# A change to a kernel

A Trainium2 kernel in raw Bass. Each change is traced through the code before it is run; then its result is given, and at the end why.

## The inputs

From the reference program:

~~~python
D_MODEL = 1024
BATCH = 1
SEQ = 256
DEPTH = 1
CHUNK = 64
Q_BLOCK = 128
N_MEM = 256
EPS = 1e-6
HG_HEADS = 4
HG_DK = 128
HG_DV = 128
HG_WIDTH = HG_HEADS * HG_DK
FOX_HEADS = 8
FOX_DH = 64
FOX_WIDTH = FOX_HEADS * FOX_DH
MEM_HEADS = 4
MEM_DH = 128
MEM_WIDTH = MEM_HEADS * MEM_DH
N_BRANCH = 3
D_FF = 2816
CONV_W = 3
IN_SPLITS = (HG_WIDTH, HG_WIDTH, HG_WIDTH, HG_WIDTH,
             FOX_WIDTH, FOX_WIDTH, FOX_WIDTH, FOX_HEADS,
             MEM_WIDTH, N_BRANCH * D_MODEL)
IN_COLS = 4 * HG_WIDTH + 3 * FOX_WIDTH + FOX_HEADS + MEM_WIDTH + N_BRANCH * D_MODEL
HEAD_DIM = 64
N_DIFF_HEADS = (D_MODEL // 2) // (2 * HEAD_DIM)
N_DIL_HEADS = (D_MODEL // 2) // HEAD_DIM
DIFF_WIDTH = N_DIFF_HEADS * 2 * HEAD_DIM
DIL_WIDTH = N_DIL_HEADS * HEAD_DIM
MIX_WIDTH = DIFF_WIDTH + DIL_WIDTH
D_FF_2 = 256 * ((8 * D_MODEL // 3 + 255) // 256)
DILATED_CONFIGS = ((128, 1), (512, 4), (2048, 16))
NUM_BUCKETS = 32
MAX_DISTANCE = 2048
_drawn_inputs = setup_inputs
def setup_inputs(seed=0):
    out = dict(first_inputs(seed))
    for name, value in second_inputs(seed + 1).items():
        if name != "x":
            out[name + "_2"] = value
    return out
def setup_inputs(seed=0):
    import zlib
    import numpy as np
    out = dict(_drawn_inputs(seed))
    spreads = {}
    factors = {'norm_mix_g': 3.459,
     'norm_mem_g': 8.0,
     'hgrn_lb_logits': 8.0,
     'hgrn_norm_g': 6.749,
     'fox_f_bias': 3.678,
     'fox_q_norm_g': 8.0,
     'fox_k_norm_g': 8.0,
     'mem_q_norm_g': 8.0,
     'mem_k_norm_g': 8.0,
     'norm_ffn_g': 11.135,
     'ffn_conv_b': 15.35,
     'ffn1_norm_2': 10.194,
     'lambda_q1_2': 200.0,
     'lambda_k2_2': 200.0,
     'ffn2_norm_2': 30.248,
     'mix_norm_2': 8.0,
     'lambda_k1_2': 64.0,
     'lambda_q2_2': 3.655,
     'subln_gain_2': 64.0,
     'rel_bias_2': 24.784}
    for name, (base, spread) in spreads.items():
        noise = np.random.default_rng([zlib.crc32(name.encode()), seed]).standard_normal(out[name].shape)
        drawn = base * np.exp(spread * noise) if base else spread * noise
        out[name] = __import__('jax').numpy.asarray(drawn.astype(out[name].dtype))
    for name, factor in factors.items():
        out[name] = (out[name] * factor).astype(out[name].dtype)
    return out
~~~

## The kernel

This version passes the check below. Parts that the changes do not touch are left out, as marked.

~~~python
import concourse.bass as bass
from concourse import mybir
from concourse.alu_op_type import AluOpType as ALU
from contextlib import ExitStack
F32 = mybir.dt.float32
F32R = mybir.dt.float32r
U8 = mybir.dt.uint8
I32 = mybir.dt.int32
ACT = mybir.ActivationFunctionType
AXX = mybir.AxisListType.X
EPS = 1e-6
ROOT = 1024 ** -0.5
# ... lines 13 to 18 left out
GAINS = ("norm_mix_g", "norm_ffn_g", "ffn1_norm_2", "mix_norm_2", "ffn2_norm_2", "norm_mem_g")
EIGHT = tuple(range(8))
PIECES = (2, 3, 0, 1)
# ... lines 22 to 30 stand in the diff
    def take(self):
        self.n += 1
        return self.banks[(self.n - 1) % len(self.banks)]
class Tiles:
    def __init__(self):
        self.at, self.full, self.free = {}, [0] * 8, [0] * 8
    def take(self, key, b, full=True):
        before = self.free[b]
        self.full[b] += full
        self.free[b] += 1
        self.at[key] = (b, self.full[b], self.free[b])
        return before
# ... lines 43 to 58 left out
def cols(w, a, n=256):
    return w[0, :, a:a + n].rearrange("(k p) n -> p k n", p=128)
def block(w, r, nr, a, n):
    return w[0, r:r + nr, a:a + n].rearrange("(k p) n -> p k n", p=128)
def weight_plan(I):
    w_in, w_in2 = I["w_in"], I["w_in_2"]
    plan = []
# ... lines 66 to 73 left out
    plan += [(("mq", u), cols(w_in, 3592 + 256 * u)) for u in range(2)]
    branches = [[(("br", bi, u), block(I[name], 0, 512, 512 * u, 512)) for u in range(2)]
                for bi, name in enumerate(("w_br_hgrn", "w_br_fox", "w_br_mem"))]
    plan += branches[0][:1]
    plan += [(("mk", u), cols(I["mem_kv_w"], 256 * u)) for u in range(2)]
    plan += [(("mv", u), cols(I["mem_kv_w"], 512 + 256 * u)) for u in range(2)]
    plan += branches[0][1:] + branches[1] + branches[2]
# ... lines 81 to 89 stand in the diff
def v3(x):
    return x.rearrange("p (t n) -> p t n", t=2)
def heads(x, n):
    return x.rearrange("p (h d) -> p h d", h=n)
def build(nc, I, cf, cmask, conehot, out, scr_r, scr_f):
    ctx = ExitStack()
    with ctx:
        def sb(name, n, dt=F32, parts=128):
            return ctx.enter_context(nc.sbuf_tensor(name, [parts, n], dt))
        def sem(name):
            return ctx.enter_context(nc.semaphore(name))
# ... lines 101 to 104 left out
        hTh, hTl = sb("hTh", 2048, F32R), sb("hTl", 2048, F32R)
        X, Hn = sb("X", 2048), sb("Hn", 2048)
# ... lines 107 to 113 left out
        BIGT = sb("BIGT", 6144)
        HG = sb("HG", 5 * 1024)
        Am, Ax = sb("Am", 1024), sb("Ax", 512)
        Iv, Sg, Vt, Vm = sb("Iv", 1024), sb("Sg", 1024), sb("Vt", 1024), sb("Vm", 1024)
        yTh, yTl = sb("yTh", 1024, F32R), sb("yTl", 1024, F32R)
        P = [sb(f"P{i}", 512) for i in range(2)]
        PT = [sb(f"PT{i}", 512) for i in range(2)]
        sm = sb("sm", 640)
        RB, diag, ones = sb("RB", 256), sb("diag", 256), sb("ones", 128)
        FL, F2 = sb("FL", 384, parts=16), sb("F2", 256)
        bank = [ctx.enter_context(nc.psum_tensor(f"ps{i}", [128, 512], F32)) for i in range(8)]
# ... lines 125 to 134 left out
        ps_full = [sem(f"ps_full{b}") for b in range(8)]
# ... lines 136 to 139 left out
        a_seq, v_seq, p_seq = sem("a_seq"), sem("v_seq"), sem("p_seq")
# ... lines 141 to 153 left out
        guard, pv_done = sem("guard"), sem("pv_done")
        oa_sq, oa_sum, oa_done, sub_made = (sem(n) for n in ("oa_sq", "oa_sum", "oa_done", "sub_made"))
        mrg_fox, mrg_all, m_hi, m_lo_pool, m_lo_dve = (
            sem(n) for n in ("mrg_fox", "mrg_all", "m_hi", "m_lo_pool", "m_lo_dve"))
# ... lines 158 to 165 left out
        Q, K, G, E0, E1 = (HG[:, 1024 * j:1024 * j + 1024] for j in range(5))
        E = (E0, E1)
        Qf, Kf = (Q, Iv[:, :]), (K, Vm[:, :])
        Qa, KA = (BIGT[:, 4096:5120], E1), BIGT[:, 5120:6144]
        Qb, KB = (Q, G), K
# ... lines 171 to 176 stand in the diff
        scratch_p, scratch_v = (small(16), small(16)), (small(16), small(16))
        stat = [(small(4), small(2)) for _ in range(5)]
        mstat = (small(4), small(2))
# ... lines 180 to 194 left out
        plan = weight_plan(I)
        U = {key: i for i, (key, _) in enumerate(plan)}
        NU = len(plan)
        tiles = Tiles()
        at = tiles.at
        unit_end = {}
        turn_no = {}
        def full(key):
            return ps_full[at[key][0]], at[key][1]
        def free(key):
            return ps_free[at[key][0]], at[key][2]
        def emptied(key):
            return ps_free[at[key][0]], 1
        def raw_view(i):
            k, n = plan[i][1].shape[1], plan[i][1].shape[2]
            return raw[i % NR][:, 0:k * n].rearrange("p (k n) -> p k n", k=k)
        def width(i):
            return plan[i][1].shape[1] * plan[i][1].shape[2]
        def hT_at(k):
            return hTh[:, k * 256:k * 256 + 256], hTl[:, k * 256:k * 256 + 256]
        def yT_at(k):
# ... lines 216 to 226 stand in the diff
        def cuts(a, i):
            return ((0, 256), (256, 512)) if not a and i >= 8 else ((0, 128), (128, 384))
        def blocks(a, i):
            return [(0, 0), (0, 1), (1, 0), (1, 1)] if not a and i >= 8 else [(0, 0), (1, 0), (1, 1)]
        def attended(a):
            return (mn1, den1, 0) if a == 0 else (mnA, denA, 12)
# ... lines 233 to 245 left out
        def pe_program(pe):
            W, T = Banks(0, 1), Banks(2, 3, 4, 5)
            WF = Banks(0, 1, 6, 7)
            def take(key, b, filled=True):
                before = tiles.take(key, b, filled)
                if before:
                    pe.wait_ge(ps_free[b], before)
                return bank[b]
            def weights(i):
                pe.wait_ge(w_lo, i + 1)
            def three(o, lw, rw, ks, first, last, ready=None):
                (lh, ll), (rh, rl) = lw, rw
                for k in ks:
                    for j, (l, r) in enumerate(((lh, rh), (lh, rl), (ll, rh))):
                        if j == 0 and ready is not None and (k == ks[0] or k % 2 == 0):
                            pe.wait_ge(*ready(k))
                        ins = pe.matmul(o, l(k), r(k), start=first and k == ks[0] and j == 0,
                                        stop=last and k == ks[-1] and j == 2)
                return ins
# ... lines 265 to 267 left out
            def weight_right(i, n, o=0, w=None):
                s, w = i % NS, w or n
                return (lambda k: wh[s][:, k * n + o:k * n + o + w], lambda k: wl[s][:, k * n + o:k * n + o + w])
            def left(src, m):
# ... lines 272 to 293 stand in the diff
                b = T.take()
                t = take(key, b)
                if split:
                    turn_no[key] = len(turn_no) + 1
                for q in range(4):
                    k, m = 2 * p + q // 2, q % 2
                    ins = pe.transpose(t[:, q * 128:q * 128 + 128], src[:, m * n + k * 128:m * n + k * 128 + 128], ident)
                ins.then_inc(ps_full[b], 1)
            def norm_turn(k, p):
                pe.wait_ge(*x_ready(k, p))
                turn(("n", k, p), X, p, 1024)
            def norm_pair(key0, key1, k):
                keys = (key0, key1)
                bs = [[WF.take(), WF.take()] for _ in range(2)]
                for half, ks in enumerate(((4, 5, 6, 7), (0, 1, 2, 3))):
                    for j in range(2):
                        i = U[keys[j]]
                        for m in range(2):
# ... lines 312 to 317 left out
                            if half:
                                ins.then_inc(ps_full[b], 1)
# ... lines 320 to 324 left out
                        if half and j == 0:
# ... lines 326 to 333 left out
                            ins.then_inc(ps_full[b], 1)
# ... lines 335 to 337 left out
            pe.transpose(t[:, 0:48], grows[:, :], ident[0:48, 0:48]).then_inc(ps_full[at["gt"][0]], 1)
# ... lines 339 to 346 left out
            for j in range(2):
                b = T.take()
                t = take(("toep", j), b)
                pe.matmul(t[0:16, 0:384], rel[:, :], oneh[:, 384 * j:384 * j + 384], start=True,
                          stop=True).then_inc(ps_full[b], 1)
# ... lines 352 to 389 left out
            def cross_products():
# ... lines 391 to 396 left out
                ins.then_inc(ps_full[b], 1)
            def hgrn_out():
                for m in range(2):
# ... lines 400 to 411 left out
                    ins.then_inc(ps_full[6 + m], 1)
# ... lines 413 to 427 left out
            pe.matmul(t[:, 128:256], diag[:, 128:256], tri, start=False, stop=True).then_inc(ps_full[b], 1)
            def score_operands(a, i, m, n):
                if a == 0 and i >= 8:
                    kb, q, k = i - 8, G, Am
                elif a == 0:
                    kb, q, k = i // 2, Qf[i % 2], Kf[i % 2]
                elif MAPS2[i][0] == "dil":
                    h = MAPS2[i][1]
                    kb, q, k = h // 2, Qb[h % 2], KB
                else:
                    _, kb, j = MAPS2[i]
                    q, k = Qa[j], KA
                return q[:, kb * 256 + m * 128:kb * 256 + m * 128 + 128], k[:, kb * 256:kb * 256 + n]
            def scores(a, i):
                b = T.take()
                t = take(("s", a, i), b)
                if a == 0 and i < 8:
                    if i % 4 == 0:
                        pe.wait_ge(*free(("ht", "fq", i // 4)))
                        pe.wait_ge(*free(("ht", "fk", i // 4)))
                    if i == 0:
                        pe.wait_ge(fk_made, 2)
                    pe.wait_ge(fq_made, i + 1)
                elif a == 0:
# ... lines 452 to 461 stand in the diff
                    l, r = score_operands(a, i, m, z - x)
                    ins = pe.matmul(t[:, x:z], l, r, start=True, stop=True)
                ins.then_inc(ps_full[b], 1)
            def turns(a, i):
                b = T.take()
                t = take(("t", a, i), b)
                pe.wait_ge(*free(("s", a, i)))
                for j, (m, kb) in enumerate(blocks(a, i)):
                    o = cuts(a, i)[m][0] + kb * 128
                    ins = pe.transpose(t[:, j * 128:j * 128 + 128], P[i % 2][:, o:o + 128], ident)
                ins.then_inc(ps_full[b], 1)
            def values(a, i):
                if a == 0:
                    h = i if i < 8 else i - 8
                    n, v = (64, Vt) if i < 8 else (128, Vm)
                    at_v = lambda kb: v[:, kb * 512 + h * n:kb * 512 + h * n + n]
                    at_o = lambda m: bank[6 + m][:, h * n:h * n + n]
# ... lines 479 to 485 left out
                elif MAPS2[i][0] == "diff":
                    _, h, side = MAPS2[i]
                    ob = bank[OBANK["diff", h]]
                    at_v = lambda kb: Vt[:, kb * 512 + h * 128:kb * 512 + h * 128 + 128]
                    at_o = lambda m: ob[:, (2 * m + side) * 128:(2 * m + side) * 128 + 128]
                    if side == 0:
                        take(("do", h), OBANK["diff", h], False)
                        if h % 2 == 0:
                            pe.wait_ge(*free(("va", h // 2)))
                else:
                    h = MAPS2[i][1]
                    g, q = h // 4, h % 4
                    ob = bank[OBANK["dil", g]]
                    at_v = lambda kb: Vm[:, kb * 512 + h * 64:kb * 512 + h * 64 + 64]
                    at_o = lambda m: ob[:, m * 256 + q * 64:m * 256 + q * 64 + 64]
                    if q == 0:
                        take(("bo", g), OBANK["dil", g], False)
                        pe.wait_ge(*free(("vb", g)))
                pe.wait_ge(*free(("t", a, i)))
# ... lines 505 to 523 stand in the diff
                turn(("ht", name, u), src, u, 512, False)
            def branch(bi, u, half, src, ready=None):
                i, b = U["br", bi, u], W.take()
                t = take(("br", bi, u, half), b)
                if half == 0:
                    weights(i)
# ... lines 530 to 533 left out
                ins.then_inc(ps_full[b], 1)
# ... lines 535 to 594 left out
            def project(k, stretches):
                for n, u in enumerate(PIECES):
                    key = ("wo", k, u)
                    if n == 0:
# ... lines 599 to 606 stand in the diff
                                if ks[-1] == 7:
                                    ins.then_inc(ps_full[bs[m]], 1)
                        unit_end[i] = full(key + (1,))
                    else:
                        toks_out(key, W, yhT_at)
# ... lines 612 to 624 stand in the diff
                t = take(("acc", f, n), acc[n]) if j == 0 else bank[acc[n]]
                return three(t[:, :], (lambda k: yTh[:, o + k * 256 + m * 128:o + k * 256 + m * 128 + 128],
                                       lambda k: yTl[:, o + k * 256 + m * 128:o + k * 256 + m * 128 + 128]),
                             weight_right(i, 1024, nh * 512, 512), (0, 1), j == 0, j == 10)
            def down_begin(f, j):
                weights(U["down", f, j])
                pe.wait_ge(y_lo, 11 * f + j + 1)
            def ffn(f, k, k_next):
# ... lines 633 to 650 left out
                for n in (2, 3, 0, 1) if k_next is not None else (2, 0, 3, 1):
                    down_part(f, 10, n).then_inc(ps_full[acc[n]], 1)
                    if k_next is not None and n == 0:
                        T.n = 0
                        norm_turn(k_next, 2)
                        norm_turn(k_next, 3)
                    if k_next is None:
                        tiles.take(("fin", n), WF.take(), False)
                unit_end[U["down", f, 10]] = full(("acc", f, 1))
# ... lines 660 to 706 stand in the diff
            hi_next = [0]
            def hi_to(i):
                while hi_next[0] <= min(i, NU - 1):
# ... lines 710 to 712 left out
                    if j >= NS:
                        act.wait_ge(*unit_end[j - NS])
                    act.wait_ge(raw_in[j % NR], 16 * (j // NR + 1))
                    act.activation(wh[j % NS][:, 0:n], raw[j % NR][:, 0:n], ACT.Copy).then_inc(w_hi, 1)
            def begin(key, ahead=2):
                hi_to(U[key] + ahead)
# ... lines 719 to 728 left out
            def squares(k, half, ready=()):
                for m in range(2):
                    if ready:
                        act.wait_ge(*ready[m])
                    before = 4 * k + 2 * (1 - half) + m - 2
                    if before >= 0:
                        act.wait_ge(sq_made, before + 1)
                    act.activation(E0[:, m * 512:m * 512 + 512], X[:, m * 1024 + half * 512:m * 1024 + half * 512 + 512],
                                   ACT.Square, scale=ROOT, accum_out=stat[k][0][:, 2 * half + m:2 * half + m + 1]).then_inc(sq_made, 1)
            def toks_scaled(dst, key, rs, n=256):
                act.wait_ge(*full(key))
                t = bank[at[key][0]]
                act.activation(dst[:, 0, :], t[:, 0:n], ACT.Copy, scale=rs[:, 0:1]).then_inc(*seq.next())
                act.activation(dst[:, 1, :], t[:, n:2 * n], ACT.Copy, scale=rs[:, 1:2]).then_inc(*emptied(key))
            def norm_turns(k, hold):
# ... lines 744 to 746 left out
                if hold is not None:
                    act.wait_ge(*unit_end[hold])
# ... lines 749 to 849 left out
            def exps(a, i):
                mn, den, base = attended(a)
                key = ("s", a, i)
                act.wait_ge(guard, 2 * (base + i) + 2)
                if i >= 2:
                    act.wait_ge(*full(("t", a, i - 2)))
                t = bank[at[key][0]]
                for m in range(2):
                    x, z = cuts(a, i)[m]
                    c = slice(2 * i + m, 2 * i + m + 1)
                    act.activation(P[i % 2][:, x:z], t[:, x:z], ACT.Exp, bias=mn[:, c], scale=-1.0,
                                   accum_out=den[:, c]).then_inc(*(emptied(key) if m else seq.next()))
# ... lines 862 to 933 left out
            def project(k):
                for n, u in enumerate(PIECES):
                    begin(("wo", k, u))
                    if n == 2:
                        act.wait_ge(*x_ready(k, 3))
                        squares(k, 1)
                        act.wait_ge(*unit_end[U["wo", k, 2] - 1])
                        for p in (2, 3):
                            turn_hi_gained(("n", k, p), p, k)
# ... lines 943 to 946 left out
            def toeplitz():
                act.wait_ge(m_lo_pool, 3)
                act.wait_ge(m_lo_dve, 1)
# ... lines 950 to 952 left out
            def ffn(f, k, yT_free, k_next):
                for j in range(11):
# ... lines 955 to 972 left out
                    if j >= 2:
                        act.wait_ge(*unit_end[U["down", f, j - 2]])
                    elif j == 0:
                        act.wait_ge(*unit_end[yT_free])
# ... lines 977 to 980 left out
                if k_next is not None:
                    hi_to(U["down", f, 10] + 2)
                    squares(k_next, 1, [free(("acc", f, 2 + m)) for m in range(2)])
                    act.wait_ge(*unit_end[U["down", f, 9] - 1])
                    for p in (2, 3):
                        turn_hi_gained(("n", k_next, p), p, k_next)
            project(1)
            toeplitz()
            ffn(0, 1, U["wo", 1, 1], 2)
            ffn(1, 2, U["down", 0, 10], 3)
            rs3 = stat[3][1]
            norm_pair(("qa", 0), 3)
# ... lines 993 to 1032 stand in the diff
                turn_hi_part(("ob", p), hTh, p)
            project(4)
            act.wait_ge(pv_done, 28)
            act.dma_start(final_gain, I["final_norm_2"].partition_broadcast(128)).then_inc(gain_in, 16)
            ffn(2, 4, U["wo", 4, 1], None)
# ... lines 1038 to 1056 left out
        def dve_program(dve):
# ... lines 1058 to 1075 left out
            def begin(key, ahead=2):
                lo_to(U[key] + ahead)
            def turn_lo_part(key, hi, lo, p, scale=None):
                h, l, t = hi[:, p * 512:p * 512 + 512], lo[:, p * 512:p * 512 + 512], bank[at[key][0]]
                dve.wait_ge(turn_hi, turn_no[key])
                if scale is None:
                    ins = dve.tensor_tensor(l, t[:, :], h.bitcast(F32), ALU.subtract)
                else:
                    ins = dve.scalar_tensor_tensor(out=l, in0=t[:, :], scalar=scale, in1=h.bitcast(F32),
                                                   op0=ALU.mult, op1=ALU.subtract)
                ins.then_inc(*emptied(key))
            def turn_lo_gained(key, p, g):
                dve.wait_ge(turn_hi, turn_no[key])
                for j in range(2):
                    c = slice(p * 512 + j * 256, p * 512 + j * 256 + 256)
                    dve.scalar_tensor_tensor(out=hTl[:, c], in0=bank[at[key][0]][:, j * 256:j * 256 + 256],
                                             scalar=gain_col(g, 2 * p + j), in1=hTh[:, c].bitcast(F32), op0=ALU.mult,
                                             op1=ALU.subtract).then_inc(*(emptied(key) if j else seq.next()))
# ... lines 1094 to 1135 left out
            def rows_scaled(dst, key, scale=None):
                o, i = v3(dst), v3(bank[at[key][0]][:, :])
                dve.wait_ge(*full(key))
                if scale is None:
                    ins = dve.tensor_tensor(o, i, by_token(2), ALU.mult)
                else:
                    ins = dve.scalar_tensor_tensor(out=o, in0=i, scalar=scale, in1=by_token(2), op0=ALU.mult, op1=ALU.mult)
                ins.then_inc(*emptied(key))
            def query_rows(dst, u, key, ms=(None,)):
                for m in ms:
                    k2 = key if m is None else key + (m,)
                    t = bank[at[k2][0]]
                    dve.wait_ge(*full(key if m is None else key + (1,)))
                    for j in range(2):
                        r = ROW[j]
                        if m is None:
                            o, i, w = v3(dst[j][r, u * 512:u * 512 + 512]), v3(t[r, :]), by_token(2)[r]
                        else:
                            o, i, w = dst[j][r, u * 512 + m * 256:u * 512 + m * 256 + 256], t[r, 0:256], RB[r, :]
                        dve.scalar_tensor_tensor(out=o, in0=i, scalar=-0.125, in1=w, op0=ALU.mult,
                                                 op1=ALU.mult).then_inc(*(emptied(k2) if j else seq.next()))
# ... lines 1157 to 1279 left out
            def hgrn_scaled():
                dve.wait_ge(ho_rs, 1)
                dve.wait_ge(g_made, 2)
                for m in range(2):
                    s = Sg[:, m * 512:m * 512 + 512]
                    dve.tensor_tensor(heads(P[m][:, :], 4), heads(bank[6 + m][:, :], 4),
                                      hoy[:, 4 * m:4 * m + 4].unsqueeze(2).to_broadcast([128, 4, 128]),
                                      ALU.mult).then_inc(*emptied(("ho", m)))
                    dve.wait_ge(*free(("ho", m)))
                    dve.tensor_tensor(s, s, P[m][:, :], ALU.mult).then_inc(ya_made, 1)
            for u in range(12):
                lo_to(U["gate", u] + (2 if u < 2 else 1))
                rows_scaled(BIGT[:, u * 512:u * 512 + 512], ("gate", u))
                if u == 0:
                    for j in range(2):
                        key = ("kq", j)
                        dve.wait_ge(*full(key))
                        dve.tensor_tensor(heads(Am[:, j * 512:j * 512 + 512], 4), heads(bank[at[key][0]][:, :], 4),
                                          ident.unsqueeze(1).to_broadcast([128, 4, 128]), ALU.mult).then_inc(*emptied(key))
# ... lines 1299 to 1313 left out
            dve.tensor_copy(F2[:, :], bank[at["fcum"][0]][:, 0:256]).then_inc(*emptied("fcum"))
# ... lines 1315 to 1320 left out
            def head_out(name, u, dst, gain_col, scale):
                key = ("ht", name, u)
                dve.wait_ge(*full(key))
                dve.tensor_scalar(dst[:, u * 512:u * 512 + 512], bank[at[key][0]][:, :], gain_col, scale, ALU.mult,
                                  ALU.mult).then_inc(*emptied(key))
            def fox_out(name, u, dst, scale):
                key = ("ht", name, u)
                dve.wait_ge(*full(key))
                for j in range(2):
                    r = ROW[j]
                    dve.tensor_scalar(dst[j][r, u * 512:u * 512 + 512], bank[at[key][0]][r, :], col(name)[r], scale,
                                      ALU.mult, ALU.mult).then_inc(*(emptied(key) if j else seq.next()))
# ... lines 1333 to 1337 left out
            def heads_done(dst, rec, dd, n, kind, i):
                dve.wait_ge(*free(("s", 0, i)))
                dve.reciprocal(rec, dd).then_inc(*seq.next())
                dve.wait_ge(pv_done, i + 1)
                dve.wait_ge(*seq.now())
                for m in range(2):
                    dve.tensor_tensor(heads(dst[:, m * 512:m * 512 + 512], n), heads(bank[6 + m][:, :], n),
                                      rec.rearrange("p (h m) -> p h m", m=2)[:, :, m:m + 1].to_broadcast([128, n, 512 // n]),
# ... lines 1346 to 1351 stand in the diff
                dve.tensor_scalar(rB[:, 0:2], rA[:, 2:4], lam[:, 0:1], None, ALU.mult).then_inc(*seq.next())
                dve.wait_ge(pv_done, 12 + i + 1)
                for m in range(2):
                    o = OA[:, m * 512 + h * 128:m * 512 + h * 128 + 128]
                    dve.wait_ge(*seq.now())
                    dve.tensor_scalar(o, ob[:, (2 * m + 1) * 128:(2 * m + 2) * 128], rB[:, m:m + 1], None,
# ... lines 1358 to 1362 left out
            def dil_out(g, i):
                r, ob = rdB[:, 8 * g:8 * g + 8], bank[OBANK["dil", g]]
                dve.wait_ge(*free(("s", 1, i)))
                dve.reciprocal(r, denA[:, 2 * i - 6:2 * i + 2]).then_inc(*seq.next())
                dve.wait_ge(pv_done, 12 + i + 1)
                dve.wait_ge(*seq.now())
                for m in range(2):
                    dve.tensor_tensor(heads(OB[:, m * 512 + g * 256:m * 512 + g * 256 + 256], 4),
                                      heads(ob[:, m * 256:m * 256 + 256], 4),
                                      r.rearrange("p (h m) -> p h m", m=2)[:, :, m:m + 1].to_broadcast([128, 4, 64]),
                                      ALU.mult).then_inc(*(emptied(("bo", g)) if m else seq.next()))
            def guards(a, i):
                mn, _, _ = attended(a)
                key = ("s", a, i)
                dve.wait_ge(*full(key))
                for m in range(2):
                    x, z = cuts(a, i)[m]
                    s, lo = bank[at[key][0]][:, x:z], mn[:, 2 * i + m:2 * i + m + 1]
                    if a == 0 and i >= 8:
                        ins = dve.tensor_reduce(lo, s, AXX, ALU.min)
                    else:
                        w = (cm if a == 0 else bias_map(i))[:, 256 - (z - x):256]
                        ins = dve.tensor_tensor_reduce(s, s, w, 1.0, 3e38, ALU.add, ALU.min, lo)
                    ins.then_inc(guard, 1)
                if a == 0:
                    fox_row(i + 1)
            def copies(a, i):
# ... lines 1390 to 1398 stand in the diff
                        heads_done(y_b, rden[:, 0:16], den1[:, 0:16], 8, "fo", i)
                    elif i == 11:
                        heads_done(y_c, rden[:, 16:24], den1[:, 16:24], 4, "mo", i)
                elif MAPS2[i][0] == "diff":
                    if MAPS2[i][2]:
                        diff_out(MAPS2[i][1], i)
# ... lines 1405 to 1419 stand in the diff
                key = ("br", bi, u, half)
                g = BIGT[:, bi * 2048 + p * 512:bi * 2048 + p * 512 + 512]
                d = merged[:, p * 512:p * 512 + 512]
                dve.wait_ge(*full(key))
                dve.tensor_tensor(g, bank[at[key][0]][:, :], g, ALU.mult).then_inc(*emptied(key))
# ... lines 1425 to 1497 left out
            dve.tensor_tensor(hTl[:, 512:1024], merged[:, 1536:2048], hTh[:, 512:1024].bitcast(F32),
                              ALU.subtract).then_inc(m_lo_dve, 1)
            def project(k):
                for n, u in enumerate(PIECES):
# ... lines 1502 to 1512 stand in the diff
                                              ALU.add).then_inc(*emptied(key + (m,)))
                    else:
                        if n == 2:
                            for p in (2, 3):
                                turn_lo_gained(("n", k, p), p, k)
                        dve.wait_ge(*full(key))
                        dve.tensor_tensor(xs, xs, v3(bank[at[key][0]][:, :]), ALU.add).then_inc(*emptied(key))
            def x_part(f, n, scale):
# ... lines 1521 to 1523 left out
                dve.scalar_tensor_tensor(out=xs, in0=bank[at["acc", f, n][0]][:, :], scalar=scale, in1=xs, op0=ALU.mult,
                                         op1=ALU.add).then_inc(*emptied(("acc", f, n)))
            def ffn(f, k, scale, k_next):
                for j in range(11):
                    n = 11 * f + j
                    ka, kv = ("up", f, j, 0), ("up", f, j, 1)
# ... lines 1530 to 1577 left out
            norm_pair(("qa", 0), 3)
            dve.wait_ge(zero_set, 4)
            query_rows(Qa, 0, ("qa", 0), (0, 1))
            pair_scaled(KA[:, 0:512], ("ka", 0))
# ... lines 1582 to 1625 stand in the diff
                m, nh = n % 2, n // 2
                c = slice(m * 1024 + nh * 512, m * 1024 + nh * 512 + 512)
# ... lines 1628 to 1631 left out
                dve.tensor_tensor(Hn[:, c], X[:, c], final_gain[:, nh * 512:nh * 512 + 512], ALU.mult).then_inc(fin_hn, 1)
# ... lines 1633 to 1639 left out
        def pool_program(pool):
# ... lines 1641 to 1669 left out
            pool.tensor_tensor(v3(ffx), v3(ffx), fb.unsqueeze(1).to_broadcast([128, 2, 8]), ALU.add).then_inc(*seq.next())
# ... lines 1671 to 1677 left out
            for a in (0, 8, 64, 72):
                pool.tensor_tensor(v3(diag[:, :])[:, :, a:a + 8], v3(ffx), v3(ffa), ALU.subtract).then_inc(lf_made, 1)
# ... lines 1680 to 1721 left out
            va = OA[:, :].rearrange("p (a d) -> p a d", d=128)
# ... lines 1723 to 1827 left out
~~~

## The check

Each version is built for the chip and then run in the instruction-level simulator with its race detector on. The run must end, and the outputs must be finite and agree with the reference within bounds. A version can fail by a data race, a semaphore race, a deadlock, NaN or inf, wrong values, a read of memory that it has not written, or a refusal by the build. The simulator fills memory that was never written with NaN and refuses most reads of bytes that still belong to an earlier tile.

## Change 1, to the kernel above

~~~diff
--- before.py
+++ after.py
@@ -22,9 +22,8 @@
 MAGIC = float(0x5F3759DF)
 HEADS = [("fq", 0), ("fk", 0), ("fq", 1), ("fk", 1), ("mq", 0), ("mq", 1), ("mk", 0), ("mk", 1)]
 MAPS1 = [("fox", h) for h in range(8)] + [("mem", h) for h in range(4)]
-MAPS2 = ([("diff", h, j) for h in (0, 1) for j in (0, 1)] + [("dil", h) for h in range(4)]
-         + [("diff", h, j) for h in (2, 3) for j in (0, 1)] + [("dil", h) for h in range(4, 8)])
-OBANK = {("diff", 0): 6, ("diff", 1): 7, ("dil", 0): 6, ("diff", 2): 7, ("diff", 3): 6, ("dil", 1): 7}
+MAPS2 = [("diff", h, j) for h in range(4) for j in (0, 1)] + [("dil", h) for h in range(8)]
+OBANK = {("diff", 0): 6, ("diff", 1): 7, ("diff", 2): 6, ("diff", 3): 7, ("dil", 0): 6, ("dil", 1): 7}
 class Banks:
     def __init__(self, *banks):
         self.banks, self.n = banks, 0
@@ -81,9 +80,9 @@
     plan += [(("wo", 1, u), cols(I["w_out"], 256 * u)) for u in PIECES]
     plan += ffn_plan(0, I["ffn_w_up"], 0, I["ffn_w_up"], FF, I["ffn_w_down"])
     plan += ffn_plan(1, I["ffn1_w_gate_2"], 0, I["ffn1_w_up_2"], 0, I["ffn1_w_down_2"])
-    for u in range(2):
-        plan += [((name, u), cols(w_in2, a + 256 * u)) for name, a in
-                 (("qa", 0), ("ka", 512), ("va", 1024), ("qb", 1536), ("kb", 2048), ("vb", 2560))]
+    for name, u, a in (("qa", 0, 0), ("ka", 0, 512), ("va", 0, 1024), ("qa", 1, 0), ("ka", 1, 512), ("va", 1, 1024),
+                       ("qb", 0, 1536), ("kb", 0, 2048), ("qb", 1, 1536), ("kb", 1, 2048), ("vb", 0, 2560), ("vb", 1, 2560)):
+        plan += [((name, u), cols(w_in2, a + 256 * u))]
     plan += [(("wo", 4, u), cols(I["w_out_2"], 256 * u)) for u in PIECES]
     plan += ffn_plan(2, I["ffn2_w_gate_2"], 0, I["ffn2_w_up_2"], 0, I["ffn2_w_down_2"])
     return plan
@@ -171,6 +170,7 @@
         ROW = (slice(0, 64), slice(64, 128))
         merged, XM = BIGT[:, 0:2048], Hn
         y_b, y_c, OA, OB = Iv, Sg, Sg, Iv
+        PT2 = PT + [Hn[:, 512 * j:512 * j + 512] for j in range(4)]
         lam4, lamp = Ax[:, 0:256], Ax[:, 256:384]
         final_gain = Q
         xv = I["x"][0].rearrange("(t p) n -> p t n", p=128)
@@ -216,11 +216,13 @@
             return yTh[:, k * 256:k * 256 + 256], yTl[:, k * 256:k * 256 + 256]
         def yhT_at(k):
             return yT_at(k) if k < 4 else hT_at(k - 4)
+        def turned(a, i):
+            return PT[i % 2] if a == 0 else PT2[i % 6]
         def x_ready(k, p):
             if k == 0:
                 return x_in[p], 16
             if k in (1, 4):
-                return free(("wo", k, p) if p != 2 else ("wo", k, 2, 1))
+                return free(("wo", k, p, 1) if p == 2 or (k, p) == (4, 3) else ("wo", k, p))
             return free(("acc", k - 2, 3 if p > 1 else 1))
         def gain_col(g, k):
             return GT[:, 8 * g + k:8 * g + k + 1]
@@ -272,22 +274,26 @@
                 return (lambda k: src(k)[0][:, m * 128:m * 128 + 128], lambda k: src(k)[1][:, m * 128:m * 128 + 128])
             def right(src):
                 return (lambda k: src(k)[0], lambda k: src(k)[1])
-            def rows_out(key, banks):
+            def rows_out(key, banks, mid=None):
                 i, b = U[key], banks.take()
                 t = take(key, b)
                 weights(i)
                 for m in range(2):
                     ins = three(t[:, m * 256:m * 256 + 256], weight_left(i, 256, m * 128), right(hT_at),
                                 EIGHT, True, True)
+                    if m == 0 and mid:
+                        mid()
                 ins.then_inc(ps_full[b], 1)
                 unit_end[i] = full(key)
-            def toks_out(key, banks, src=hT_at, ready=None):
+            def toks_out(key, banks, src=hT_at, ready=None, mid=None):
                 i, b = U[key], banks.take()
                 t = take(key, b)
                 weights(i)
                 for m in range(2):
                     ins = three(t[:, m * 256:m * 256 + 256], left(src, m), weight_right(i, 256), EIGHT, True, True,
                                 ready if m == 0 else None)
+                    if m == 0 and mid:
+                        mid()
                 ins.then_inc(ps_full[b], 1)
                 unit_end[i] = full(key)
             def turn(key, src, p, n, split=True):
@@ -452,10 +458,11 @@
                     if i % 2 == 0:
                         pe.wait_ge(*free(("ht", "mq", (i - 8) // 2)))
                         pe.wait_ge(*free(("ht", "mk", (i - 8) // 2)))
-                elif i in (0, 8):
+                elif i in (0, 4):
                     pe.wait_ge(*free(("ka", 0, 1) if i == 0 else ("ka", 1)))
                     pe.wait_ge(zero_set, 4)
-                elif i in (4, 12):
+                elif i in (8, 12):
+                    pe.wait_ge(*free(("qb", i // 12)))
                     pe.wait_ge(*free(("kb", i // 12)))
                 for m in range(2):
                     x, z = cuts(a, i)[m]
@@ -505,19 +512,15 @@
                 for m in range(2):
                     js = [(j, kb) for j, (m2, kb) in enumerate(blocks(a, i)) if m2 == m]
                     for x, (j, kb) in enumerate(js):
-                        ins = pe.matmul(at_o(m), PT[i % 2][:, j * 128:j * 128 + 128], at_v(kb),
+                        ins = pe.matmul(at_o(m), turned(a, i)[:, j * 128:j * 128 + 128], at_v(kb),
                                         start=x == 0, stop=x == len(js) - 1)
                 ins.then_inc(pv_done, 1)
             def attend(a, i):
-                n = 12 if a == 0 else 16
-                early = a == 1 and i != 12
-                if early and i < n:
-                    scores(a, i)
-                if 0 <= i - 1 < n:
+                if 0 <= i - 1 < 12:
                     turns(a, i - 1)
-                if 0 <= i - 2 < n:
+                if 0 <= i - 2 < 12:
                     values(a, i - 2)
-                if not early and i < n:
+                if i < 12:
                     scores(a, i)
             def head_turn(name, u, src):
                 pe.wait_ge(h_made, HEADS.index((name, u)) + 1)
@@ -599,8 +602,8 @@
                         i, bs = U[key], [W.take(), W.take()]
                         ts = [take(key + (m,), bs[m]) for m in range(2)]
                         weights(i)
-                        for ks, before in stretches:
-                            before()
+                        for ks, operands_made in stretches:
+                            pe.wait_ge(*operands_made)
                             for m in range(2):
                                 ins = three(ts[m][:, 0:256], left(yhT_at, m), weight_right(i, 256), ks, ks[0] == 0,
                                             ks[-1] == 7)
@@ -612,13 +615,7 @@
                         if n == 2:
                             norm_turn(k, 2)
                             norm_turn(k, 3)
-            def merged_01():
-                pe.wait_ge(m_lo_pool, 2)
-            def merged_2():
-                pe.wait_ge(m_lo_pool, 3)
-            def merged_3():
-                pe.wait_ge(m_lo_dve, 1)
-            project(1, (((0, 1, 2, 3), merged_01), ((4, 5), merged_2), ((6, 7), merged_3)))
+            project(1, (((0, 1, 2, 3), (m_lo_pool, 2)), ((4, 5), (m_lo_pool, 3)), ((6, 7), (m_lo_dve, 1))))
             acc = (4, 5, 2, 3)
             def down_part(f, j, n):
                 i, m, nh, o = U["down", f, j], n % 2, n // 2, j % 2 * 512
@@ -660,47 +657,69 @@
             ffn(0, 1, 2)
             ffn(1, 2, 3)
             norm_pair(("qa", 0), ("ka", 0), 3)
+            def step(s=None, t=None, vs=()):
+                if s is not None:
+                    scores(1, s)
+                if t is not None:
+                    turns(1, t)
+                for v in vs:
+                    values(1, v)
             toks_out(("va", 0), W)
-            rows_out(("qb", 0), W)
-            attend(1, 0)
-            rows_out(("kb", 0), W)
-            attend(1, 1)
-            toks_out(("vb", 0), W)
-            attend(1, 2)
-            attend(1, 3)
-            rows_out(("qa", 1), W)
-            attend(1, 4)
-            attend(1, 5)
-            rows_out(("ka", 1), W)
-            attend(1, 6)
-            attend(1, 7)
-            toks_out(("va", 1), W)
-            attend(1, 8)
-            attend(1, 9)
-            rows_out(("qb", 1), W)
-            attend(1, 10)
-            attend(1, 11)
-            rows_out(("kb", 1), W)
-            attend(1, 12)
-            attend(1, 13)
-            toks_out(("vb", 1), W)
-            attend(1, 14)
-            attend(1, 15)
+            step(0)
+            rows_out(("qa", 1), W, mid=lambda: step(1, 0))
+            step(2, 1, [0])
+            rows_out(("ka", 1), W, mid=lambda: step(3, 2, [1]))
+            step(None, 3, [2])
+            toks_out(("va", 1), W, mid=lambda: step(4, None, [3]))
+            step(5, 4)
+            rows_out(("qb", 0), W, mid=lambda: step(6, 5, [4]))
+            step(7, 6, [5])
+            rows_out(("kb", 0), W, mid=lambda: step(None, 7, [6]))
+            step(None, None, [7])
+            rows_out(("qb", 1), W, mid=lambda: step(8))
+            step(9, 8)
+            rows_out(("kb", 1), W, mid=lambda: step(10, 9))
+            step(11, 10)
+            toks_out(("vb", 0), W, mid=lambda: step(12, 11))
+            step(13, 12)
             pe.wait_ge(oa_done, 1)
             for p in range(2):
                 turn(("oa", p), OA, p, 512)
-            attend(1, 16)
-            def first_heads():
-                pe.wait_ge(*free(("oa", 0)))
-                pe.wait_ge(*free(("oa", 1)))
-            def other_heads():
-                attend(1, 17)
-                pe.wait_ge(*free(("bo", 1)))
-                for p in range(2):
-                    turn(("ob", p), OB, p, 512)
-                pe.wait_ge(*free(("ob", 0)))
-                pe.wait_ge(*free(("ob", 1)))
-            project(4, (((0, 1, 2, 3), first_heads), ((4, 5, 6, 7), other_heads)))
+            toks_out(("vb", 1), W, mid=lambda: step(14, 13, [8, 9]))
+            step(15, 14, [10, 11])
+            key_a, key_b = ("wo", 4, PIECES[0]), ("wo", 4, PIECES[1])
+            def begin_unit(key, banks):
+                weights(U[key])
+                return [take(key + (m,), banks.take()) for m in range(2)]
+            def stretch(key, ts, ks):
+                for m in range(2):
+                    ins = three(ts[m][:, 0:256], left(yhT_at, m), weight_right(U[key], 256), ks, ks[0] == 0, ks[-1] == 7)
+                    if ks[-1] == 7:
+                        ins.then_inc(ps_full[at[key + (m,)][0]], 1)
+                if ks[-1] == 7:
+                    unit_end[U[key]] = full(key + (1,))
+            ts_a = begin_unit(key_a, W)
+            pe.wait_ge(*free(("oa", 0)))
+            pe.wait_ge(*free(("oa", 1)))
+            stretch(key_a, ts_a, (0, 1, 2, 3))
+            step(None, 15, [12, 13, 14])
+            ts_b = begin_unit(key_b, T)
+            stretch(key_b, ts_b, (0, 1, 2, 3))
+            pe.wait_ge(*free(("bo", 0)))
+            turn(("ob", 0), OB, 0, 512)
+            step(None, None, [15])
+            pe.wait_ge(*free(("ob", 0)))
+            stretch(key_a, ts_a, (4, 5))
+            pe.wait_ge(*free(("bo", 1)))
+            turn(("ob", 1), OB, 1, 512)
+            stretch(key_b, ts_b, (4, 5))
+            pe.wait_ge(*free(("ob", 1)))
+            stretch(key_a, ts_a, (6, 7))
+            stretch(key_b, ts_b, (6, 7))
+            toks_out(("wo", 4, PIECES[2]), W, yhT_at)
+            norm_turn(4, 2)
+            norm_turn(4, 3)
+            toks_out(("wo", 4, PIECES[3]), W, yhT_at)
             ffn(2, 4, None)
         def act_program(act):
             seq = Count(a_seq)
@@ -993,40 +1012,40 @@
             begin(("va", 0))
             act.wait_ge(rstd_made, 4)
             toks_scaled(v3(Vt[:, :])[:, :, 0:256], ("va", 0), rs3)
+            exps(1, 0)
+            begin(("qa", 1))
+            exps(1, 1)
+            exps(1, 2)
+            begin(("ka", 1))
+            exps(1, 3)
+            begin(("va", 1))
+            exps(1, 4)
+            toks_scaled(v3(Vt[:, :])[:, :, 256:512], ("va", 1), rs3)
+            exps(1, 5)
             begin(("qb", 0))
-            exps(1, 0)
-            begin(("kb", 0))
-            exps(1, 1)
-            begin(("vb", 0))
-            exps(1, 2)
-            exps(1, 3)
-            toks_scaled(v3(Vm[:, :])[:, :, 0:256], ("vb", 0), rs3)
-            begin(("qa", 1))
-            exps(1, 4)
-            exps(1, 5)
-            begin(("ka", 1))
             exps(1, 6)
             exps(1, 7)
-            begin(("va", 1))
+            begin(("kb", 0))
+            begin(("qb", 1))
             exps(1, 8)
             exps(1, 9)
-            toks_scaled(v3(Vt[:, :])[:, :, 256:512], ("va", 1), rs3)
-            begin(("qb", 1))
+            act.wait_ge(*free(("do", 3)))
+            act.activation(E0, OA[:, :], ACT.Square).then_inc(oa_sq, 1)
+            begin(("kb", 1))
             exps(1, 10)
             exps(1, 11)
-            begin(("kb", 1))
+            begin(("vb", 0))
             exps(1, 12)
+            toks_scaled(v3(Vm[:, :])[:, :, 0:256], ("vb", 0), rs3)
             exps(1, 13)
-            act.wait_ge(*free(("do", 3)))
-            act.activation(E0, OA[:, :], ACT.Square).then_inc(oa_sq, 1)
             begin(("vb", 1))
-            toks_scaled(v3(Vm[:, :])[:, :, 256:512], ("vb", 1), rs3)
-            exps(1, 14)
-            exps(1, 15)
             act.wait_ge(sub_made, 1)
             act.wait_ge(*unit_end[U["down", 1, 10]])
             for p in range(2):
                 turn_hi_part(("oa", p), yTh, p, gs)
+            exps(1, 14)
+            exps(1, 15)
+            toks_scaled(v3(Vm[:, :])[:, :, 256:512], ("vb", 1), rs3)
             hi_to(U["wo", 4, 2] + 2)
             act.wait_ge(*unit_end[U["vb", 1]])
             for p in range(2):
@@ -1346,6 +1365,8 @@
                                       ALU.mult).then_inc(*emptied((kind, m)))
             def diff_out(h, i):
                 ob = bank[OBANK["diff", h]]
+                if h:
+                    dve.wait_ge(*free(("do", h - 1)))
                 dve.wait_ge(*free(("s", 1, i)))
                 dve.reciprocal(rA, denA[:, 2 * i - 2:2 * i + 2]).then_inc(*seq.next())
                 dve.wait_ge(*seq.now())
@@ -1390,9 +1411,10 @@
                 key = ("t", a, i)
                 n = 128 * len(blocks(a, i))
                 dve.wait_ge(*full(key))
-                if i >= 2:
-                    dve.wait_ge(pv_done, attended(a)[2] + i - 1)
-                dve.tensor_copy(PT[i % 2][:, 0:n], bank[at[key][0]][:, 0:n]).then_inc(*emptied(key))
+                held = 2 if a == 0 else 6
+                if i >= held:
+                    dve.wait_ge(pv_done, attended(a)[2] + i - held + 1)
+                dve.tensor_copy(turned(a, i)[:, 0:n], bank[at[key][0]][:, 0:n]).then_inc(*emptied(key))
             def outs(a, i):
                 if a == 0:
                     if i == 7:
@@ -1405,15 +1427,11 @@
                 elif MAPS2[i][1] % 4 == 3:
                     dil_out(MAPS2[i][1] // 4, i)
             def attend(a, i):
-                n = 12 if a == 0 else 16
-                early = a == 1 and i != 12
-                if early and i < n:
-                    guards(a, i)
-                if 0 <= i - 1 < n:
+                if 0 <= i - 1 < 12:
                     copies(a, i - 1)
-                if 0 <= i - 2 < n:
+                if 0 <= i - 2 < 12:
                     outs(a, i - 2)
-                if not early and i < n:
+                if i < 12:
                     guards(a, i)
             def gated(bi, u, half):
                 p = 2 * u + half
@@ -1502,11 +1520,7 @@
                     key = ("wo", k, u)
                     xs = v3(X[:, :])[:, :, u * 256:u * 256 + 256]
                     begin(key)
-                    if n == 0:
-                        if k == 4:
-                            attend(1, 17)
-                            for p in range(2):
-                                turn_lo_part(("ob", p), hTh, hTl, p)
+                    if n == 0 or (k, n) == (4, 1):
                         for m in range(2):
                             dve.wait_ge(*full(key + (m,)))
                             dve.tensor_tensor(xs[:, m, :], xs[:, m, :], bank[at[key + (m,)][0]][:, 0:256],
@@ -1582,44 +1596,67 @@
             dve.wait_ge(toep_in, 16)
             dve.wait_ge(lam_made, 1)
             begin(("va", 0))
-            attend(1, 0)
+            guards(1, 0)
+            guards(1, 1)
+            copies(1, 0)
+            begin(("qa", 1))
+            guards(1, 2)
+            copies(1, 1)
+            query_rows(Qa, 1, ("qa", 1))
+            guards(1, 3)
+            copies(1, 2)
+            outs(1, 1)
+            begin(("ka", 1))
+            rows_scaled(KA[:, 512:1024], ("ka", 1))
+            copies(1, 3)
+            guards(1, 4)
+            outs(1, 3)
+            begin(("va", 1))
+            guards(1, 5)
+            copies(1, 4)
+            guards(1, 6)
+            copies(1, 5)
             begin(("qb", 0))
+            guards(1, 7)
+            copies(1, 6)
             query_rows(Qb, 0, ("qb", 0))
-            attend(1, 1)
+            outs(1, 5)
+            copies(1, 7)
             begin(("kb", 0))
             rows_scaled(K[:, 0:512], ("kb", 0))
-            attend(1, 2)
-            attend(1, 3)
-            begin(("vb", 0))
-            attend(1, 4)
-            attend(1, 5)
-            begin(("qa", 1))
-            query_rows(Qa, 1, ("qa", 1))
-            attend(1, 6)
-            attend(1, 7)
-            begin(("ka", 1))
-            rows_scaled(KA[:, 512:1024], ("ka", 1))
-            attend(1, 8)
-            attend(1, 9)
-            begin(("va", 1))
-            attend(1, 10)
-            attend(1, 11)
+            outs(1, 7)
+            guards(1, 8)
             begin(("qb", 1))
+            guards(1, 9)
+            copies(1, 8)
             query_rows(Qb, 1, ("qb", 1))
-            begin(("kb", 1))
-            rows_scaled(K[:, 512:1024], ("kb", 1))
-            attend(1, 12)
-            attend(1, 13)
+            guards(1, 10)
+            copies(1, 9)
             dve.wait_ge(oa_sq, 1)
             dve.tensor_reduce(oass, E0.rearrange("p (a d) -> p a d", d=128), AXX, ALU.add).then_inc(oa_sum, 1)
-            begin(("vb", 1))
             dve.tensor_scalar(gs, col("sub"), 1.0 - (0.8 - 0.6), None, ALU.mult).then_inc(sub_made, 1)
-            attend(1, 14)
-            attend(1, 15)
+            begin(("kb", 1))
+            guards(1, 11)
+            rows_scaled(K[:, 512:1024], ("kb", 1))
+            copies(1, 10)
+            guards(1, 12)
+            copies(1, 11)
+            begin(("vb", 0))
+            guards(1, 13)
+            copies(1, 12)
             dve.wait_ge(sub_made, 1)
             for p in range(2):
                 turn_lo_part(("oa", p), yTh, yTl, p, gs)
-            attend(1, 16)
+            guards(1, 14)
+            copies(1, 13)
+            begin(("vb", 1))
+            guards(1, 15)
+            copies(1, 14)
+            outs(1, 11)
+            copies(1, 15)
+            turn_lo_part(("ob", 0), hTh, hTl, 0)
+            outs(1, 15)
+            turn_lo_part(("ob", 1), hTh, hTl, 1)
             project(4)
             ffn(2, 4, 0.5, None)
             for n in (2, 0, 3, 1):
~~~

### Trace

1. Hunks in order.
 - `MAPS2`/`OBANK`: all diff maps are i=0..7, all dil maps i=8..15; banks 6, 7.
 - `weight_plan`: second-layer units reordered to qa0 ka0 va0 qa1 ka1 va1 qb0 kb0 qb1 kb1 vb0 vb1.
 - `PT2`: six transposed-probability slots, four of them in `Hn`.
 - `turned`, and `x_ready(4,3)`, which now names `("wo",4,3,1)`.
 - `rows_out`/`toks_out`: `mid` callback between the two m halves.
 - `scores`: waits at i=0, 4, 8, 12. `values`: reads `turned`. `attend`: limited to 12 maps.
 - PE `project`: a wait tuple replaces callbacks, and only k=1 uses it. New `step` schedule; wo4 split into stretches on W and T banks.
 - ACT: `exps`/`begin` reordered. DVE: `diff_out` wait, `copies` held by 6, project(4) n=1 over two banks, new schedule.

2. Map indices. `diff_out(h, i)` is called at i=2h+1 and reads `denA[:, 2i-2:2i+2]`, maps 2h and 2h+1, which are consecutive. `dil_out(0,11)` reads columns 16..23, maps 8..11; `dil_out(1,15)` reads 24..31. Scores i=4 are diff head 2, the `KA` columns made by ka1; i=12 is dil head 4, made by qb1 and kb1. The body of `bias_map` is left out; its call receives i, and the printed lines look heads up through `MAPS2[i]`.

3. Banks 6 and 7. Bank 6 carries do0, do2, bo0; bank 7 carries do1, do3, bo1. Each `take` waits for the earlier count: v4 waits for outs(1,1), v6 for outs(1,3), v8 for outs(1,5), v12 for outs(1,7). DVE issues each before anything depending on those values. DVE therefore never reads a bank that PE is refilling, which would be the collision described by the Trainium skill's PSUM page.

4. PT2 reuse. `copies(1,i)` for i>=6 waits `pv_done >= 12+i-5`. PE issues values 0..15 in order, so values(i-6) raises it to 12+(i-6)+1 = 12+i-5, exactly the reader of that slot. For i=6 it is 13 (v0), for i=12 it is 19 (v6), for i=15 it is 22 (v9). A slot holds at most 384 of 512 columns, and four of 512 fill `Hn`'s 2048.

5. Does `Hn` hold something live? It is `XM` during the first layer's merge, and the final `tensor_tensor(Hn[:, c], X[:, c], ...)` writes it at the end. Printed FFN and norm lines use X, E0, yTh and hTh. The toeplitz wait on `m_lo_pool`/`m_lo_dve` points at the merged half of BIGT for the bias maps. Any omitted use in `ffn(0, ...)` or `ffn(1, ...)` precedes the norm of stage 3, whose results DVE needs before its copies. Nothing printed shows a concurrent user.

6. T banks, four in rotation. The take order is s0 s1 t0 s2 t1 s3 t2 t3 s4 s5 t4 s6 t5 s7 t6 t7 s8 s9 t8 s10 t9 s11 t10 s12 t11 s13 t12 oa0 oa1 s14 t13 s15 t14 t15 wo3m0 wo3m1 ob0 ob1 n2 n3. Each waits for the one four back: s4 for copies 1, s6 for copies 3, s8 for copies 5, s10 for copies 7, s15 for the lo half of oa0, t15 for exps 14, wo3m0 for copies 13, wo3m1 for exps 15, ob0 for copies 14, n2 for the wo3 add. All have producers earlier in their own queues.

7. Can the three queues lock? First trips: DVE does g0, g1, c0, then `begin(("qa",1))`, which needs ACT's conversion after e0; e0 needs only g0. s1 and t0 sit in qa1, whose weights were prepared by `begin(("va",0))`. outs(1,1) needs v1 in the middle of ka1, prepared by `begin(("va",0))`. Closed.

8. Middle trip: s4 waits `free(("ka",1))`; DVE scales ka1 before g4. outs(1,3) precedes `begin(("va",1))`, and v3 in va1 needs c3 and va1's weights, ready since `begin(("qa",1))`. v4 waits va1's scaling, which ACT issues before e5. outs(1,7) needs v7, which needs c7, earlier on DVE. ACT's wait on do3 after e9 follows from outs(1,7), before g8. Closed.

9. Late trip: PE waits `oa_done` after t12. ACT's square follows e9, DVE reduces after c9, and pool supplies the rest in left-out lines. ACT turns the oa halves before e14; DVE's lo half precedes g14. s15 needs oa0 free, satisfied. `begin_unit(key_a, W)` needs vb0 and vb1 drained; ACT drains vb1 after e15, and s15 precedes it on PE. Closed.

10. wo4 tail. t15 needs e15; v12 needs vb1 drained and do3 free. ob0 waits bo0, freed by outs(1,11), which needs pv_done 24 = v11, issued before. c15 comes next, then v15, then outs(1,15) on pv_done 28. Could ACT's `hi_to(U["wo",4,2] + 2)` wait on wo4's own first unit? The old order also needed ob after that same call, so NS is at least 3 and it waits at most for vb1. `turn_no` order oa0, oa1, ob0, ob1, n2, n3 matches ACT's order.

11. Operands of the stretches. `yhT_at(4)`, `(5)` are hT columns 0..511, the ob0 turn; (6), (7) are ob1; each stretch follows its `free` wait. ACT rewrites hTh after `unit_end[vb1]`, and DVE's hTl follows `turn_hi`. Each m has its own bank, and `start` is raised only when `ks[0] == 0`, so interleaved groups do not clear each other's bits in the sense of the Trainium skill's PSUM page. With `mid`, other matmuls hit other banks; the m=1 start comes after m=0 is complete.

12. P, X, W. `exps(1,i)` waits full t of i-2 before rewriting P. DVE adds key_a then key_b per bank, so `free(("wo",4,3,1))` covers both X pieces for `squares` and `norm_turn`. W reuse two back: ka1 after va0, vb0 after qb1's rows, wo4,0 after key_a m0's add. Query rows qb are now waited for explicitly. `final_gain` overwrites Q only after pv_done 28, past every score.

13. Weighing: no printed line gives an unordered access or a cycle. The riskiest new access is `copies` into `Hn` as PT2, closed on reuse by `pv_done` at 12+i-5 and on first use by the preceding norm; the remaining risk lies in left-out users of `Hn` and in `bias_map`. The forecast is that it passes.

Verdict before the run: it passes the check (chance of passing: 81 in 100).

### Result

The version passed the check. It also gave the right result on a Trainium2 chip.

## Why change 1 passed

A near version failed with a data race:

~~~text
RaceCondition: Single-core race (core 0)
WRITE(sm) without proper synchronization with prior op READ(sm) which is DVE instruction #654, but this WRITE is only synchronized with DVE instructions through #653.
Prior Instruction I-10334 : DVE TensorScalarPtr wait:S[v_seq]>=122 out=[dt.float32@Sg_set+768:[[1024, 128], [1, 128]]] in=[dt.float32@ps6_set+256:[[512, 128], [1, 128]], dt.float32@sm_set+416:[[640, 128], [1, 1]], dt.float32@Sg_set+768:[[1024, 128], [1, 128]]] op0=AluOpType.mult reverse0=False op1=AluOpType.subtract reverse1=False apply_transpose=False is_tensor_scalar_addr=False is_scalar_tensor_tensor=True is_tensor_tensor_scan=False negate_second_output=False  update:S[ps_free6]++1
[cut]
~~~

From that version to this one:

~~~diff
--- before.py
+++ after.py
@@ -1366,4 +1366,6 @@
             def diff_out(h, i):
                 ob = bank[OBANK["diff", h]]
+                if h:
+                    dve.wait_ge(*free(("do", h - 1)))
                 dve.wait_ge(*free(("s", 1, i)))
                 dve.reciprocal(rA, denA[:, 2 * i - 2:2 * i + 2]).then_inc(*seq.next())
~~~

The fragile place is the reuse of `rA` and `rB`, small columns of `sm`, by successive `diff_out` calls. In the message the prior read writes `Sg_set+768` from `ps6_set+256`, with scalar `sm_set+416`, and increments `ps_free6`. That is the last product of `diff_out(2, 5)`, m=1. The write is not named; it is likely `dve.reciprocal(rA, ...)` of `diff_out(3, 7)`.

Before that reciprocal the near version waits only on `free(("s", 1, i))`, an ACT increment. `copies(1, 7)` and the kb0 rows come between the two calls, but what they wait for reaches back no further than DVE work issued before that product. v7 does follow `copies(1, 7)`, yet its `pv_done` wait stands after the reciprocal. The message agrees: synchronized only through #653, the read being #654.

`dve.wait_ge(*free(("do", h - 1)))` waits for that very `ps_free6` increment. For the earlier pairs the printed order already supplies a path: s4 waits for the ka1 rows issued after `outs(1, 1)`, and t6 waits for `copies(1, 4)` issued after `outs(1, 3)`.

The deciding rule comes from the message: on DVE, same-engine program order alone does not order a read with a later overwrite.

The trace in hindsight. The forecast was right, but no step decided the real risk: step 1 lists "`diff_out` wait" and no later step tests what it protects. Step 3 closes banks 6 and 7 only, and step 13 calls `Hn` the riskiest access. The recounted numbers hold: `pv_done` 13 for copies 6, 19 for copies 12 (12+12-5), 22 for copies 15, 24 for `outs(1,11)`, and the 40 takes of the T rotation. Step 2 on `bias_map`, step 5 on `Hn` users and step 9 on pool's share of `oa_done` rest on left-out lines. The simulator pass settles that these raise no fault in the check, and the chip result was right too.

To carry over. When a reordering moves successive calls of a helper that share small scratch columns closer together, check that each first overwrite comes behind a wait that covers the completion of the previous call's last read, or behind an explicit drain, even on the same engine.
